# A change to a kernel

A Trainium2 kernel in Tile. Each change is traced through the code before it is run; then its result is given, and at the end why.

## The inputs

From the reference program:

~~~python
D_MODEL = 1024
BATCH = 1
SEQ = 512
DEPTH = 2
GRID_W = 64
CTX_LEN = 256
N_EVEN = (DEPTH + 1) // 2
N_ODD = DEPTH // 2
EPS = 1e-6
FOURIER_GROUPS = 4
FOURIER_GROUP_DIM = 128
FOURIER_WIDTH = FOURIER_GROUPS * FOURIER_GROUP_DIM
CONV_GROUPS = 4
CONV_WIDTH = 512
CONV_K = 3
EVEN_IN = FOURIER_WIDTH + 3 * CONV_WIDTH
EVEN_OUT = FOURIER_WIDTH + CONV_WIDTH
N_HEADS = 16
N_KV_HEADS = 4
GQA_GROUP = N_HEADS // N_KV_HEADS
HEAD_DIM = 64
Q_DIM = N_HEADS * HEAD_DIM
KV_DIM = N_KV_HEADS * HEAD_DIM
QKV_OUT = Q_DIM + 2 * KV_DIM
WINDOW = 128
ATT_BLOCK = 128
ROPE_BASE = 10000.0
ROPE_PAIRS_PER_AXIS = HEAD_DIM // 4
NEG_INF = -1e30
N_GROUPS = 4
EXPERTS_PER_GROUP = 8
N_EXPERTS = N_GROUPS * EXPERTS_PER_GROUP
TOP_K = 2
D_FF_EXPERT = 512
MOE_BLOCK = 128
kernel_name = "hybrid_fourier_conv_swa_hmoe_dit"
_drawn_inputs = setup_inputs
def setup_inputs(seed: int = 0) -> dict:
    key = jax.random.key(seed)
    ks = jax.random.split(key, 24)
    D = D_MODEL
    def nrm(k, shape, s):
        return jax.random.normal(k, shape, jnp.float32) * s
    return {
        "x": nrm(ks[0], (BATCH, SEQ, D), 1.0),
        "c": nrm(ks[1], (BATCH, D), 1.0),
        "ctx": nrm(ks[2], (BATCH, CTX_LEN, D), 1.0),
        "c_ctx": nrm(ks[3], (D,), 1.0),
        "w_mod": nrm(ks[4], (DEPTH, D, 6 * D), 0.5 * D ** -0.5),
        "b_mod": nrm(ks[5], (DEPTH, 6 * D), 0.01),
        "norm_mix_g": 1.0 + nrm(ks[6], (DEPTH, D), 0.02),
        "norm_ffn_g": 1.0 + nrm(ks[7], (DEPTH, D), 0.02),
        "w_in_even": nrm(ks[8], (N_EVEN, D, EVEN_IN), D ** -0.5),
        "conv_w": nrm(ks[9], (N_EVEN, CONV_K, CONV_WIDTH), CONV_K ** -0.5),
        "w_out_even": nrm(ks[10], (N_EVEN, EVEN_OUT, D), EVEN_OUT ** -0.5),
        "w_qkv": nrm(ks[11], (N_ODD, D, QKV_OUT), D ** -0.5),
        "q_norm_g": 1.0 + nrm(ks[12], (N_ODD, HEAD_DIM), 0.02),
        "k_norm_g": 1.0 + nrm(ks[13], (N_ODD, HEAD_DIM), 0.02),
        "sink_logit": nrm(ks[14], (N_ODD, N_HEADS), 1.0),
        "w_o": nrm(ks[15], (N_ODD, Q_DIM, D), Q_DIM ** -0.5),
        "w_router_g": nrm(ks[16], (DEPTH, D, N_GROUPS), D ** -0.5),
        "b_router_g": nrm(ks[17], (DEPTH, N_GROUPS), 0.01),
        "w_router_e": nrm(ks[18], (DEPTH, D, N_EXPERTS), D ** -0.5),
        "b_router_e": nrm(ks[19], (DEPTH, N_EXPERTS), 0.01),
        "w1": nrm(ks[20], (DEPTH, N_EXPERTS, D, D_FF_EXPERT), D ** -0.5),
        "w3": nrm(ks[21], (DEPTH, N_EXPERTS, D, D_FF_EXPERT), D ** -0.5),
        "w2": nrm(ks[22], (DEPTH, N_EXPERTS, D_FF_EXPERT, D), D_FF_EXPERT ** -0.5),
    }
def setup_inputs(seed=0):
    import zlib
    import numpy as np
    out = dict(_drawn_inputs(seed))
    spreads = {}
    factors = {'ctx': 2.875,
     'b_mod': 2.83,
     'norm_mix_g': 3.422,
     'norm_ffn_g': 3.579,
     'q_norm_g': 23.656,
     'k_norm_g': 22.098,
     'sink_logit': 8.0,
     'b_router_g': 31.098,
     'b_router_e': 7.757}
    for name, (base, spread) in spreads.items():
        noise = np.random.default_rng([zlib.crc32(name.encode()), seed]).standard_normal(out[name].shape)
        drawn = base * np.exp(spread * noise) if base else spread * noise
        out[name] = __import__('jax').numpy.asarray(drawn.astype(out[name].dtype))
    for name, factor in factors.items():
        out[name] = (out[name] * factor).astype(out[name].dtype)
    return out
~~~

## The kernel

This version passes the check below. Parts that the changes do not touch are left out, as marked.

~~~python
import math
from contextlib import contextmanager
import numpy as np
import concourse.bass as bass
import concourse.tile as tile
from concourse import mybir
from concourse.bass import ds
F32 = mybir.dt.float32
F32R = mybir.dt.float32r
BF = mybir.dt.bfloat16
I32 = mybir.dt.int32
AF = mybir.ActivationFunctionType
# ... lines 13 to 16 left out
D = 1024
# ... lines 18 to 33 left out
def host_constants():
    c = np.zeros((128, NCST), np.float32)
    def put(n, v):
        a, b = CST[n]
        c[:, a:b] = v
    p = np.arange(128)
    put("ident", np.eye(128))
    put("iota", p[None, :])
    put("pcol", p[:, None])
    put("gw", np.arange(4, 0, -1)[None, :])
    put("ew", np.arange(8, 0, -1)[None, :])
    put("blk", (np.arange(6) + 1)[None, :])
    def dft(n, scale):
        a = 2 * np.pi * (np.outer(np.arange(n), np.arange(n)) % n) / n
        return np.cos(a) * scale, np.sin(a) * scale
    def radix(n, r, scale):
        k = np.arange(128)[:, None, None] * (r * np.arange(128)[None, None, :] + np.arange(r)[None, :, None]) % n
        t = 2 * np.pi * k / n
        return np.ascontiguousarray(np.stack([np.cos(t) * scale, -np.sin(t) * scale], 2).reshape(128, -1)).astype(np.float32)
# ... lines 53 to 70 left out
def body(tc, I, out, upto=None, dbg=None):
    nc = tc.nc
    V, S, G, T, Y = nc.vector, nc.scalar, nc.gpsimd, nc.tensor, nc.sync
    def pool(name, bufs=1, side="left", space=None):
        kw = dict(name=name, bufs=bufs, reuse_waits="tile")
        if space is None:
            kw["side"] = side
        else:
            kw["space"] = space
        g = tc.tile_pool(**kw)
        p = g.__enter__()
        p_close[id(p)] = g
        return p
    p_close = {}
    @contextmanager
    def in_order(*engines, chain=None):
        bb = nc.cur_bb.bb
        n0 = len(bb.instructions)
        yield
        prev = {} if chain is None else chain
        for i in bb.instructions[n0:]:
            if i.engine in engines:
                if i.engine in prev:
                    tc.add_manual_dep(i, prev[i.engine], mybir.DependencyInfo(mybir.DependencyClass.NoSync, mybir.DependencyReason.DATA), reason="order")
                prev[i.engine] = i.name
    def close(*ps):
        for p in ps:
            p_close.pop(id(p)).__exit__(None, None, None)
# ... lines 99 to 101 left out
    small = pool("small", 2)
# ... lines 103 to 119 left out
    epst = stat.tile([128, 1], F32, name="epst")
    V.memset(epst, EPS)
    rsq = stat.tile([128, 2, 4], F32, name="rsq")
    def slot(i, shape, dt=F32):
        return R0.tile(shape, dt, name=f"w{i}")
    def rstd_steps(ss, n, div, bias=None, out=None):
        v = small.tile([128, n], F32, name=f"rv{n}")
        V.tensor_scalar(v, ss, 1.0 / div, EPS if bias is None else bias, op0=ALU.mult, op1=ALU.add)
        s = small.tile([128, n], F32, name=f"rs{n}")
        S.activation(s, ss, AF.Sqrt, bias=epst if bias is None else bias, scale=1.0 / div)
        yield
        r = small.tile([128, n], F32, name=f"rr{n}")
        V.reciprocal(r, s)
        t = small.tile([128, n], F32, name=f"rt{n}")
        V.scalar_tensor_tensor(t, r, -0.5, r, op0=ALU.mult, op1=ALU.mult)
        V.tensor_mul(t, t, v)
        r2 = small.tile([128, n], F32, name=f"rq{n}") if out is None else out
# ... lines 137 to 140 left out
    def rows_and_logits(m, xm, hq, a2, b2, ws, crow, route, h2dst, wk, psum):
# ... lines 142 to 144 left out
        ss = small.tile([128, 1], F32, name="ss")
        if last:
            s0 = small.tile([128, 1], F32, name="s0")
            r0 = small.tile([128, 1], F32, name="rb")
            S.activation(h2[:, 0:512], xm[:, 0:512], AF.Square, accum_out=s0)
            V.tensor_scalar(r0, s0, 1.0 / D, EPS, op0=ALU.mult, op1=ALU.add)
            if not parts:
                G.tensor_mul(h2[:, 0:512], xm[:, 0:512], a2[:, 0:512])
            yield
        hT = wk.tile([128, 8, 128], F32, name="hT")
        for hf in range(2):
# ... lines 156 to 158 left out
            S.copy(hT[:, hf * 4:hf * 4 + 4, :], p)
# ... lines 160 to 164 left out
        else:
            S.activation(h2, xm, AF.Square, accum_out=ss)
            if not parts:
                G.tensor_mul(h2, xm, a2)
            r = rstd_of(ss, 1, D)
        if parts:
            hi, lo = h2dst[m]
            S.activation(hi, xm, AF.Copy, scale=r)
# ... lines 173 to 176 left out
            else:
                route.lower.append(rest)
        else:
            V.scalar_tensor_tensor(h2, h2, r, b2, op0=ALU.mult, op1=ALU.add)
            route.wrote = (S if last else G).dma_start(h2dst[m * 128:(m + 1) * 128, :], h2)
# ... lines 182 to 189 left out
        def f(shape, dt=F32):
            n = math.prod(shape[1:])
            w = n if dt in (F32, I32) else (n + 1) // 2
            r = next(r for r in room if r[1] + w <= r[0].shape[1])
            v = r[0][0:shape[0], r[1]:r[1] + w]
            r[1] += w
            if dt != F32:
                v = v.bitcast(dt)[:, 0:n]
            if len(shape) > 2:
                ax = "abcd"[:len(shape) - 1]
                v = v.rearrange(f"p ({' '.join(ax)}) -> p {' '.join(ax)}", **dict(zip(ax[1:], shape[2:])))
            return v
# ... lines 202 to 206 left out
    class Route:
        def __init__(self, NT, tb, t, psum, acc, spill, quads=0):
# ... lines 209 to 212 left out
            self.lower = []
# ... lines 214 to 322 left out
        def rest(self, psum):
# ... lines 324 to 443 left out
            tot = t([128, 1])
            V.tensor_reduce(tot, lim, axis=AX.X, op=ALU.add)
            V.tensor_copy(tb["tot"], tot)
# ... lines 447 to 490 left out
    def overflow(layer, NT, tb, wt, w7, w8, mps, near, n_it):
        with tc.If(n_it > 0):
# ... lines 493 to 499 left out
            with tc.For_i(0, n_it, 1) as it:
# ... lines 501 to 524 left out
                else:
# ... lines 526 to 536 left out
                    G.indirect_dma_start(out=xo, out_offset=None, in_=h2_d, in_offset=bass.IndirectOffsetOnAxis(ap=gi[:, 0:1], axis=0),
# ... lines 538 to 569 left out
                for m in range(NT):
# ... lines 571 to 576 left out
                    for hf in range(2):
# ... lines 578 to 581 left out
                        V.tensor_add(near["x1"][m][:, hs], near["x1"][m][:, hs], tmp)
# ... lines 583 to 588 left out
    def tc_value(ap, lo, hi):
        return nc.values_load(ap, min_val=lo, max_val=hi, skip_runtime_bounds_check_because="bounded by the shapes")
    def moe(layer, NT, tb, ring, mp, mps, near):
# ... lines 592 to 605 left out
        after = dict(zip(order, order[1:]))
# ... lines 607 to 613 left out
        for i in range(len(at), 3 * NE):
            at.append(at[i - nslot])
        def fill(n=nslot):
            if near["spill"] or not loaded[0]:
                load(n)
            else:
                with in_order(mybir.EngineType.SP, chain=loads):
                    load(n)
        def load(n):
            while queue:
# ... lines 624 to 634 left out
                for ab in pair:
                    name, t = names[j][ab], ring[at[i + ab % 2]]
                    if wn == "w2" and j == last:
                        w = src[wn][layer, name].rearrange("o (p k) f -> (o p) k f", p=128)
                        v = t.rearrange("p (k f) -> p k f", k=4)
                        for h, a, b in ((0, 0, 4), (1, 0, 2), (1, 2, 4)) if NT == 4 else ((0, 0, 4), (1, 0, 4)):
                            hs = slice(h * 512, h * 512 + 512)
                            todo.append((h * 4 + a, v[:, a:b, hs], w[:, a:b, hs]))
                    else:
                        w = src[wn][layer, name].rearrange("o (p k) f -> (o p) (k f)", p=128)
                        for a, b in ((0, 4), (4, 6), (6, 8)) if wn == "w3" and j == last and NT == 4 else ((0, 4), (4, 8)):
                            todo.append((a, t[:, a * 512:b * 512], w[:, a * 512:b * 512]))
# ... lines 647 to 649 left out
                for _, t, w in todo:
                    issued.append(Y.dma_start(t, w).ins)
                    if j == last or 12 < len(issued) <= 24:
                        tc.add_manual_dep(issued[-1], issued[-2].name,
                                          mybir.DependencyInfo(mybir.DependencyClass.NoSync, mybir.DependencyReason.DATA), reason="order")
                    if len(issued) in near["held"]:
                        tc.add_manual_dep(issued[-1], near["held"][len(issued)].ins.name,
                                          mybir.DependencyInfo(mybir.DependencyClass.Sync, mybir.DependencyReason.DATA), reason="pace")
                    if 2 < len(issued) <= (14 if near["spill"] else 8):
                        tc.add_manual_dep(issued[-1], issued[-3].name,
                                          mybir.DependencyInfo(mybir.DependencyClass.Sync, mybir.DependencyReason.DATA), reason="pace")
        X, OT, Yr = {}, {}, {}
        def gather(j):
            return G.indirect_dma_start(out=near["xg"], out_offset=None, in_=h2_d,
# ... lines 664 to 669 left out
        def tokens_slots(j):
# ... lines 671 to 674 left out
            S.copy(oh, p)
            return oh
        def take(oh, hf):
            if near["h2"]:
# ... lines 679 to 684 left out
                S.copy(near["xr"][:, hf * 512:hf * 512 + 512], p)
            return near["xr" if near["h2"] else "xg"].rearrange("t (p k) -> t k p", k=8)
        def turn(j, xr, hf):
# ... lines 688 to 693 left out
            else:
                S.copy(X[j][:, hf * 4:hf * 4 + 4, :], p)
        def modulate(out, p, k):
            return S.activation(out, p, AF.Identity, bias=near["md"][:, 0, k:k + 1], scale=near["md"][:, 1, k:k + 1])
        def rows(j, hf, py_, between=lambda: None):
            ys = py_[hf]
            hs = slice(hf * 512, hf * 512 + 512)
            if split(j):
                yc = mp.tile([128, 512], F32, name="sg", bufs=2)
                V.scalar_tensor_tensor(yc, py_[0], near["gsc"][:, j + hf:j + hf + 1], near["grow"][1][:, hs], op0=ALU.mult, op1=ALU.mult)
                ys = py_[1 - hf]
                V.scalar_tensor_tensor(ys, py_[0], tb["gs"][:, j + hf:j + hf + 1], near["grow"][0][:, hs], op0=ALU.mult, op1=ALU.mult)
                V.tensor_add(ys, ys, yc)
            elif NT > 4:
                yc = mp.tile([128, 512], F32, name="sg", bufs=2)
                V.scalar_tensor_tensor(yc, ys, near["gsc"][:, j:j + 1], near["grow"][1][:, hs], op0=ALU.mult, op1=ALU.mult)
                V.scalar_tensor_tensor(ys, ys, tb["gs"][:, j:j + 1], near["grow"][0][:, hs], op0=ALU.mult, op1=ALU.mult)
                V.tensor_add(ys, ys, yc)
            elif j == last:
                Yr[j, hf] = [mp.tile([128, 512], F32, name="sg", bufs=2)]
                V.scalar_tensor_tensor(Yr[j, hf][0], ys, tb["gs"][:, j:j + 1], near["grow"][0][:, hs], op0=ALU.mult, op1=ALU.mult)
                return between()
            else:
                V.scalar_tensor_tensor(ys, ys, tb["gs"][:, j:j + 1], near["grow"][0][:, hs], op0=ALU.mult, op1=ALU.mult)
            Yr[j, hf] = [mp.tile([128, 512], F32R, name=f"y{hf}{i}", bufs=2 if both else 1) for i in range(2)]
            hi = S.copy(Yr[j, hf][0], ys)
            between()
            V.tensor_sub(Yr[j, hf][1], ys, Yr[j, hf][0].bitcast(F32))
            return hi
        def add(js, hf, m):
            xs = near["x1"][m][:, hf * 512:hf * 512 + 512]
            p = mps.tile([128, 512], F32, name="cp", bufs=2)
            js = js if isinstance(js, tuple) else (js,)
            for n, j in enumerate(js):
                for i, y in enumerate(Yr[j, hf]):
                    ot = OT[j][:, m * 128:(m + 1) * 128]
                    T.matmul(p, ot if len(Yr[j, hf]) > 1 else ot.bitcast(F32), y, start=n == 0 and i == 0, stop=n == len(js) - 1 and y is Yr[j, hf][-1])
            return V.tensor_add(xs, xs, p)
        both = NT > 4
        n_it = []
        PE = mybir.EngineType.PE
        chain = {}
# ... lines 736 to 744 left out
        def beyond():
            free = [ring[i] for i in at[3 * NE - nslot:3 * NE - 2]]
            overflow(layer, NT, tb, free[:4], *free[4:], mps, near, n_it[0] if n_it else tc_value(tb["tot"][0:1, 0:1], 0, 12))
            chain.clear()
# ... lines 749 to 752 left out
        def step(n):
            js = steps[n]
            j, end = js[0], n + 1 == len(steps)
            nj = None if end else steps[n + 1][0]
            ne = len(members(j))
            sl = 128 // ne
            H, P1, HT = {}, {}, {}
            banks = ("yp", "p") if any(len(x) > 1 for x in steps[:n]) else ("p", "yp")
            todo = [] if end and near["late"] else due(end)
            if near["late"]:
# ... lines 763 to 769 stand in the diff
                        issued.append(d.ins)
            def adds(k):
                for _ in range(min(k, len(todo))):
                    add(*todo.pop(0))
            with in_order(PE, chain=chain):
                for i, wn in enumerate(("w1", "w3")):
                    for b in js:
                        if b != j and i == 0:
                            X[b] = mp.tile([128, 8, 128], F32, name="xt", bufs=2 if both else 1)
# ... lines 779 to 794 left out
                        if i == 0:
                            H[b] = mp.tile([128, 512], F32, name="sg", bufs=2)[:, cs]
                            si = S.activation(H[b], ps[:, cs], AF.Silu)
# ... lines 798 to 805 left out
            if end and near["late"]:
                return last_step(j, H[j], P1[j], banks)
            for b in js:
                hm = V.tensor_mul(H[b], H[b], P1[b])
            if near["late"] and n == len(steps) - 2:
                near["late"].gains(hm.ins)
            with in_order(PE, chain=chain):
                def middle(b):
                    nk = 2 if split(b) else 4
                    hv = H[b].rearrange("t (p k) -> t k p", k=nk)
# ... lines 816 to 819 left out
                    S.copy(HT[b][:, 0:nk], p[:, 0:nk])
# ... lines 821 to 848 left out
                for b in js:
# ... lines 850 to 854 left out
                    for c, (hf, q) in enumerate([] if split(b) else [(h, k) for h in range(2) for k in range(4)] if end
# ... lines 856 to 860 left out
                        if end and not near["late"]:
                            if c == 3:
                                rows(j, 0, py_)
# ... lines 864 to 870 left out
                    if not end:
                        for hf in range(2):
                            rows(b, hf, py_)
                            left[hf].append(b)
# ... lines 875 to 879 left out
        def last_step(j, H, P1, banks):
            L_, D_ = near["late"], mybir.EngineType
            f = near["xg"]
            acc, hv = {}, H.rearrange("t (p k) -> t k p", k=4)
            def part(m, hf, js, place=None, stop=False):
                if place:
                    acc[m, hf] = mps.tile([128, 512], F32, name=place, bufs=2 if place == "cp" else 1)
                ys = [(x, y) for x in js for y in Yr[x, hf]]
                for c, (x, y) in enumerate(ys):
                    T.matmul(acc[m, hf], OT[x][:, m * 128:(m + 1) * 128], y, start=bool(place) and c == 0, stop=stop and c == len(ys) - 1)
            def put(m, hf):
                xs = near["x1"][m][:, hf * 512:hf * 512 + 512]
                near["done"] = V.tensor_add(xs, xs, acc[m, hf])
            def whole(m, hf):
                part(m, hf, left[hf] + [j], "cp", True)
                put(m, hf)
# ... lines 896 to 900 left out
            def scaled_rows(hf):
                V.tensor_mul(py_[hf], py_[hf], f[:, hf * 512:hf * 512 + 512])
                S.copy(Yr[j, hf][0], py_[hf])
            def lower(hf):
                V.tensor_sub(Yr[j, hf][1], py_[hf], Yr[j, hf][0].bitcast(F32))
            with in_order(D_.DVE, D_.Activation, chain=chain):
                V.tensor_scalar(f, near["grow"][0], tb["gs"][:, j:j + 1], None, op0=ALU.mult)
                V.scalar_tensor_tensor(f, near["grow"][1], near["gsc"][:, j:j + 1], f, op0=ALU.mult, op1=ALU.add)
# ... lines 909 to 921 stand in the diff
                for q in range(4):
                    T.transpose(p[:, q, :], hv[:, q, :], ident)
                HT = mp.tile([128, 4, 128], F32, name="ht", bufs=2)
                S.copy(HT, p)
# ... lines 926 to 971 stand in the diff
                near["held"].update({i: gather(0) for i in (13,)})
            one_hot(0)
            if near["h2"]:
                for f in near["lower"]:
                    lo = f()
                    tc.add_manual_dep(lo.ins, near["mark"].ins.name,
                                      mybir.DependencyInfo(mybir.DependencyClass.NoSync, mybir.DependencyReason.DATA), reason="order")
                    near["mark"] = lo
            with in_order(mybir.EngineType.PE, chain=near["chain"]):
# ... lines 981 to 991 left out
            with tc.issue_after(near["mark"].ins):
# ... lines 993 to 996 left out
            with in_order(mybir.EngineType.PE, mybir.EngineType.DVE):
                if not near["late"]:
                    rows(last, 1, py_, lambda: [near["done"](m, 0, add(last, 0, m)) for m in range(2, NT)])
# ... lines 1000 to 1004 left out
    fdp = pool("fdp")
    sil = fdp.tile([128, 8, 32], F32, name="sil")
    G.memset(sil, 0.0)
    craw = fdp.tile([128, 2, 8], F32, name="craw")
# ... lines 1009 to 1011 left out
    bm = fdp.tile([128, 512], F32, name="bm")
    G.memset(bm, 0.0)
    class ModFeed:
        def __init__(self, groups, psum_tile, whole=True):
            self.whole = whole
# ... lines 1017 to 1020 left out
        def load(self, i):
            if self.ld < len(self.todo):
# ... lines 1023 to 1025 left out
                for h in ((0, 1), (1, 2)) if self.whole and self.ld == 3 else ((0, 2),):
                    r = (Y if self.ld < 4 or not self.whole else G).dma_start(w[:, h[0]:h[1]], src[:, h[0]:h[1]])
                self.wt[self.ld] = (w, i)
                self.ld += 1
                return r.ins
        def step(self, again=-1):
# ... lines 1032 to 1036 left out
            if q == 0:
                bsrc = I["b_mod"][l, g * 2048:(g + 1) * 2048].rearrange("(q n) -> q n", q=4)
                for s in range(2):
                    G.dma_start(bm[s:128:32, :], bsrc)
            first, last = (q == 0, q == 3) if self.whole else (True, True)
# ... lines 1042 to 1048 left out
            if again is not None:
# ... lines 1050 to 1052 left out
            if q == 3:
                for s in range(2):
                    G.dma_start(mod_d[l, s, g * 2048:(g + 1) * 2048].rearrange("(q n) -> q n", q=4), bm[s:128:32, :])
    class SumFeed:
# ... lines 1057 to 1067 left out
        def tile(self):
            self.at += 1
            return self.rooms[self.at % len(self.rooms)].tile([128, D], F32, name="mw", bufs=2)
        def load(self):
            if self.ld < len(self.todo):
                v, k = self.todo[self.ld]
                self.ld += 1
                self.w.append(self.tile())
                G.dma_start(self.w[-1], I["w_mod"][self.layer].rearrange("(p k) n -> p k n", k=8)[:, k, v * D:(v + 1) * D])
# ... lines 1077 to 1090 left out
        def finish(self, v):
            ps, b = psB([128, 512]), self.tile()
            rows = b[0:64:32, 0:512]
            G.dma_start(rows, I["b_mod"][self.layer, v * D:(v + 1) * D].rearrange("(q n) -> q n", q=2))
# ... lines 1095 to 1098 left out
            G.dma_start(mod_d[self.layer, 0, v * D:(v + 1) * D].rearrange("(q n) -> q n", q=2), rows)
    xsrc = [I["x"][0, m * 128:(m + 1) * 128, :] for m in range(4)] + [I["ctx"][0, m * 128:(m + 1) * 128, :] for m in range(2)]
    pp = pool("ps0", space=PSUM)
    def psA(shape):
        return pp.tile(shape, F32, name="A", bufs=2)
# ... lines 1104 to 1113 left out
    def load_x():
        if len(xts) < 6:
            xts.append(st.tile([128, D], F32, name="xt", bufs=4))
            queue.append(Y.dma_start(xts[-1], xsrc[len(xts) - 1]).ins)
# ... lines 1118 to 1121 left out
    for i in range(2):
        queue.append(feed.load(i))
# ... lines 1124 to 1129 left out
    for m in range(6):
        xt = xts[m]
        ss = small.tile([128, 1], F32, name="ss")
        S.activation(psA([128, D]), xt, AF.Square, accum_out=ss)
# ... lines 1134 to 1137 left out
        for hf in range(2):
# ... lines 1139 to 1141 left out
            if hf:
                S.copy(dst[:, hf * 4:hf * 4 + 4, c0:c0 + 128], p)
# ... lines 1144 to 1147 left out
        if m == 1:
            load_x()
            load_x()
            for i in range(2, 4):
                queue.append(feed.load(i))
            for a, b in zip(queue, queue[1:]):
                tc.add_manual_dep(b, a.name, mybir.DependencyInfo(mybir.DependencyClass.NoSync, mybir.DependencyReason.DATA), reason="order")
    for i in range(2):
        feed.step(None)
    wraw = slot(0, [128, 8, 512])
    for c0, c1 in ((0, 128), (128, 512)):
        Y.dma_start(wraw[:, :, c0:c1], wv[:, :, c0:c1])
# ... lines 1160 to 1164 left out
    p = psA([64, 8, 128])
# ... lines 1166 to 1175 left out
    def split_pre(g):
        w = wraw[:, :, g * 128:(g + 1) * 128]
        S.copy(wpre[:, g, 0], w)
        (V if g else G).tensor_sub(wpre[:, g, 1], w, wpre[:, g, 0].bitcast(F32))
    for s, xn in ((0, xnl), (1, xnc)):
        if s == 0:
            split_pre(0)
        for k in range(8):
            E = G if s or k > 4 else V
            if s == 0 and k > 4:
                V.tensor_scalar(hhi[s][:, k, :], xn[:, k, :], A1[:, s, k:k + 1], AB[:, s, 0, k:k + 1], op0=ALU.mult, op1=ALU.add)
            else:
                mm["hi", s, k] = S.activation(hhi[s][:, k, :], xn[:, k, :], AF.Identity, bias=AB[:, s, 0, k:k + 1], scale=A1[:, s, k:k + 1])
            E.tensor_scalar(xn[:, k, :], xn[:, k, :], A1[:, s, k:k + 1], AB[:, s, 0, k:k + 1], op0=ALU.mult, op1=ALU.add)
            E.tensor_sub(hlo[s][:, k, :], xn[:, k, :], hhi[s][:, k, :].bitcast(F32))
    close(st)
    ym = [R1a.tile([128, 2, 8, 256], F32R, name=f"r{i}") for i in range(2)]
    def put_y(g, pieces):
        if len(ym) == 2:
            ym.append(R1a.tile([128, 2, 8, 256], F32R, name="r2"))
        for i, v in enumerate(pieces):
            S.copy(ym[i][:, 0, g, :], v)
# ... lines 1198 to 1217 left out
    def proj_pre():
        ps = [psA([128, L + LC]) for _ in range(2)]
        for s in range(2):
            for g in range(2):
                if s == 0 and g == 1:
                    with tc.issue_after(mm["hi", 0, 4].ins):
# ... lines 1224 to 1228 left out
            if s == 0:
                with tc.issue_after(mm["last"].ins):
                    feed.step()
        return ps
    def proj(wr):
        ps = psA([128, L + LC])
        for kh in range(2):
            w = wr(kh * 4)
            whi = tp.tile([128, 4, 128], F32R, name="whi", bufs=3)
            S.copy(whi, w)
# ... lines 1239 to 1246 left out
    def four_a(g):
        ps = pre[g] if g < 2 else proj(lambda k0: wraw[:, k0:k0 + 4, g * 128:(g + 1) * 128])
        aT = tp.tile([128, L + LC + 4], F32, name="t3", bufs=2)
        S.copy(aT[:, 0:L + LC], ps)
        return aT
    def four_b(g, aT):
        U = fp.tile([128, 6, 256], F32, name="U")
        for mm in range(3):
# ... lines 1255 to 1258 left out
            S.copy(U[:, 2 * mm:2 * mm + 2, :], p)
# ... lines 1260 to 1275 left out
        ps = psA([128, L + LC])
# ... lines 1277 to 1286 left out
    for g in range(4):
        aT = four_a(g)
        if g:
            with tc.issue_after(mm["last"].ins):
                feed.step()
        if g == 0:
            with tc.issue_after(mm["last"].ins):
                sums = SumFeed(1, (2, 3, 4, 5), sp)
        if prev is not None:
# ... lines 1296 to 1304 left out
    def router_loads(layer, t, E, places):
# ... lines 1306 to 1313 left out
        for s_, place in enumerate(places):
            md.append(place.rearrange("p (a k) -> p a k", a=2))
# ... lines 1316 to 1319 left out
    for j in range(4):
        wr4 = wconv[j]
        pc = proj(lambda k0: wr4[:, k0:k0 + 4, 1, :])
        if prev is not None:
            four_b(3, prev)
            prev = None
            close(fp)
# ... lines 1327 to 1332 left out
        S.copy(csb[:, 0:L + LC], pc)
# ... lines 1334 to 1336 left out
        if j == 2:
            wout = load_wout(0, 3)
            whl0 = [slot(2, [128, 8, 512], F32R)]
            for k in range(8):
                S.copy(whl0[0][:, k, :], wout[:, k, :])
            rw0 = fdp.tile([128, 512], F32, name="bm")
            rw0 = router_loads(0, rw0, G, [rw0[:, 336:352], rw0[:, 352:368]])
# ... lines 1344 to 1347 left out
        S.activation(z[:, 1:1 + N2], u[:, 1:1 + N2], AF.Copy, scale=cw[:, 1, j:j + 1])
# ... lines 1349 to 1353 left out
        if j == 3:
            whl0.append(slot(1, [128, 8, 512], F32R))
# ... lines 1356 to 1362 left out
    close(cp, tp, sp, hp)
    def mixer_out(layer, NT, lhs, raws, whls, x1, psA, psB, hq, rq, mk_route, h2dst, mdp, rw=None):
        if rw is None:
# ... lines 1366 to 1383 left out
        for hf in range(2):
            wraw, whl = raws(hf), whls[hf]
            for j in range(8 if wraw is not None else 0):
                S.copy(whl[0][:, j, :], wraw[:, j, :])
                V.tensor_sub(whl[1][:, j, :], wraw[:, j, :], whl[0][:, j, :].bitcast(F32))
            rl = {}
            def tile(m):
                nonlocal gr, a2, b2, gfr, route
                s = 0 if m < 4 else 1
                if m in (0, 4):
                    gr = row(rq, "gr", mod_d[layer, s, 2 * D + hf * 512:2 * D + hf * 512 + 512], Y if hf or layer else G, bufs=2)
                    if hf and NT > 4:
                        E = G if m else Y
                        if m:
                            a2 = gfr
                        else:
                            a2 = row(hq, "a2", mod_d[layer, s, 4 * D:5 * D], E)
                            gfr = row(rq, "gfr", I["norm_ffn_g"][layer])
                            V.scalar_tensor_tensor(a2, a2, 1.0, gfr, op0=ALU.add, op1=ALU.mult)
                            t = row(hq, "h2", mod_d[layer, 1, 4 * D:5 * D], bufs=3)
                            V.scalar_tensor_tensor(gfr, t, 1.0, gfr, op0=ALU.add, op1=ALU.mult)
                        b2 = row(hq, "b2", mod_d[layer, s, 3 * D:4 * D], E)
                    if not hf:
                        router(s)
                if hf:
                    if m == 0:
                        route = mk_route()
                    rl[m] = rows_and_logits(m, x1[m], hq, a2, b2, ws[s], crow[s], route, h2dst, rq, psB)
                    if m == NT - 1:
                        next(rl[m])
                ps = psA([128, 512])
                for j in range(8):
                    if j == 4:
                        yield
                    for i, (a, b) in enumerate(((0, 0), (1, 0), (0, 1))):
                        T.matmul(ps, lhs(m, a, j), whl[b][:, j, :], start=j == 0 and i == 0, stop=j == 7 and i == 2)
                if layer == 0 and hf == 0 and m < 2:
                    feed.step()
                hs = slice(hf * 512, hf * 512 + 512)
                V.tensor_mul(ps, ps, gr)
                V.tensor_add(x1[m][:, hs], x1[m][:, hs], ps)
                yield
# ... lines 1426 to 1430 left out
            PE, DVE = mybir.EngineType.PE, mybir.EngineType.DVE
            chain = {}
            going = []
            for m in range(NT):
                with in_order(*((PE, DVE) if m else (PE,)), chain=chain):
# ... lines 1436 to 1440 left out
                    going = [g for g in going if next(g, 0) is None]
                    if m > 0:
                        next(rl[m - 1])
                    for a, b in zip(cuts, cuts[1:]):
                        if b == m:
                            going.append(route.tiles(a, b))
                            next(going[-1])
            with in_order(PE, DVE, chain=chain):
                next(rl[m])
                going = [g for g in going if next(g, 0) is None]
                next(rl[m])
                going.append(route.tiles(cuts[-2], NT))
# ... lines 1453 to 1455 left out
        route.md, route.chain = mds[0], chain
# ... lines 1457 to 1459 left out
    tb = {"gate": lst.tile([128, 2, 6], F32, name="gate"), "pos": lst.tile([128, 12], F32, name="pos"),
          "tok": lst.tile([128, 17], F32, name="tok"), "gs": lst.tile([128, 18], F32, name="gs"),
          "gi": lst.tile([128, 17], I32, name="gi"), "even": lst.tile([1, 16], I32, name="even"), "odd": lst.tile([1, 16], I32, name="odd"),
          "tot": lst.tile([128, 1], I32, name="tot")}
    x1p = pool("x1p", side="right")
    x1 = [x1p.tile([128, D], F32, name=f"x{m}") for m in range(6)]
# ... lines 1466 to 1468 left out
    for m in range(6):
        Y.dma_start(x1[m], xsrc[m])
    rt0 = []
    def mk_route0():
        rt0.append(slot(0, [128, 4096]))
        return Route(6, tb, carve(rt0[0]), psB, lambda sh: pp.tile(sh, F32, name="M", bufs=1), 1)
    route = mixer_out(0, 6, lambda m, a, j: ym[m // 2][:, a, j, (m % 2) * 128:(m % 2) * 128 + 128],
                      lambda hf: load_wout(1, 0) if hf else None, [whl0, [R1b.tile([128, 8, 512], F32R, name=f"r{i}") for i in (3, 4)]],
                      x1, psA, psB, hq, rq, mk_route0, h2_d, rq, rw0)
    close(rq, hq, pp)
# ... lines 1479 to 1494 left out
    def shifted(mp, tb, n, m):
        r = [tb["tok"]]
        for i in range(1, n):
            r.append(mp.tile([128, 17], F32, name=f"tok{i}"))
# ... lines 1499 to 1507 left out
    def split_to(wraw, whi, wlo, E, ks=range(8)):
        for k in ks:
            S.copy(whi[:, k, :], wraw[:, k, :])
            E.tensor_sub(wlo[:, k, :], wraw[:, k, :], whi[:, k, :].bitcast(F32))
        return [(whi[:, k, :], wlo[:, k, :]) for k in range(8)]
    wkv = []
    wraw = r0.rearrange("p (k n) -> p k n", k=8)
    class Late:
# ... lines 1516 to 1519 left out
        def gains(self, ins):
            bb = nc.cur_bb.bb
            n0 = len(bb.instructions)
            gains()
            tc.add_manual_dep(bb.instructions[n0], ins.name, mybir.DependencyInfo(mybir.DependencyClass.NoSync, mybir.DependencyReason.DATA), reason="order")
        def weights(self):
            return [Y.dma_start(wraw[:, h * 4:h * 4 + 4], qkv[:, h * 4:h * 4 + 4, 1024:1536]) for h in range(2)]
        def cast(self, a, b):
            if not a:
                wkv.append((slot(1, [128, 8, 512], F32R), slot(2, [128, 8, 512], F32R)))
# ... lines 1530 to 1539 stand in the diff
            V.tensor_scalar(rsq[:, m, 2:3], rsq[:, m, 0:1], 1.0 / D, EPS, op0=ALU.mult, op1=ALU.add)
# ... lines 1541 to 1547 stand in the diff
    hfs = []
    scaled = []
    def modulated(m, xn, hf_, psum):
        s = 0 if m < 4 else 1
        xv = xn.rearrange("t (p k) -> t k p", k=8)
        for hf in range(2):
            p = psum([128, 4, 128])
            for q in range(4):
                T.transpose(p[:, q, :], xv[:, hf * 4 + q, :], ident)
            for q in range(4):
                k = hf * 4 + q
                if hf:
                    scaled.append(S.activation(hf_[:, k, :], p[:, q, :], AF.Identity, bias=AB[:, s, 0, k:k + 1], scale=A1[:, s, k:k + 1]))
                else:
                    V.tensor_scalar(hf_[:, k, :], p[:, q, :], A1[:, s, k:k + 1], AB[:, s, 0, k:k + 1], op0=ALU.mult, op1=ALU.add)
    near = {"chain": route.chain, "quads": 0, "late": Late(), "h2": None, "spill": 1, "x1": x1, "xg": mx_[:, 0, :], "grow": [mx_[:, 1, :], mx_[:, 2, :]],
            "iota": slots_iota(mp)}
    G.memset(near["xg"], 0.0)
# ... lines 1566 to 1588 left out
        for i in range(1, 3):
            V.tensor_scalar(near["tok"][i][:, FIXED:17], tb["tok"][:, FIXED:17], -256.0 * i, None, op0=ALU.add)
    run(rest0)
    close(mps, R1b, R1a, mp)
    pp = pool("ps1", space=PSUM)
    kvp = pool("kvp")
    ap_ = pool("att")
    ro = pool("ro")
    rot = ro.tile([128, 2, 4, 2, 64], F32, name="rot")
# ... lines 1598 to 1603 stand in the diff
        w = slot(i, [128, 8, 512])
        Y.dma_start(w, qkv[:, :, c0:c0 + 512])
        return w
    def split_w(wraw):
        lo, hi = [[wp.tile([128, 640], F32R, name="P", bufs=16)[:, 0:512] for _ in range(8)] for _ in range(2)]
        for k in range(8):
            S.copy(hi[k], wraw[:, k, :])
        for k in range(8):
            V.tensor_sub(lo[k], wraw[:, k, :], hi[k].bitcast(F32))
        return list(zip(hi, lo))
# ... lines 1614 to 1620 stand in the diff
        return pp.tile(shape, F32, name="B", bufs=3)
    def qk_norm_rope(ps, nh, a, m, wk, rope, dst):
        n = nh * 64
        sq = wk.tile([128, n], F32, name="sq")
        S.activation(sq, ps, AF.Square)
        ss = small.tile([128, nh], F32, name=f"ss{nh}")
        V.tensor_reduce(ss, sq.rearrange("p (h d) -> p h d", d=64), axis=AX.X, op=ALU.add)
        r = rstd_of(ss, nh, 64)
        o = wk.tile([128, n], F32, name="qo")
        ov = o.rearrange("p (h d) -> p h d", d=64)
        pv = ps.rearrange("p (h d) -> p h d", d=64)
        if rope:
# ... lines 1633 to 1639 left out
            G.tensor_add(o, o, t)
# ... lines 1641 to 1643 left out
        S.copy(dst[:, :, 0].bitcast(F32R), dst[:, :, 1])
        (G if nh == 8 and m < 2 else V).tensor_sub(dst[:, :, 1], dst[:, :, 1], dst[:, :, 0])
    def toks(m):
        return (0, slice(m * 128, (m + 1) * 128)) if m < 4 else (1, slice((m - 4) * 128, (m - 3) * 128))
    def proj_qkv(m, whl, order):
        ps = psA([128, 512])
        st, ms = toks(m)
        for i, (h, b) in enumerate(order((hhi, 0), (hlo, 0), (hhi, 1))):
            for k in range(8):
                T.matmul(ps, h[st][:, k, ms], whl[k][b], start=k == 0 and i == 0, stop=k == 7 and i == 2)
        return ps
    def st_norm(m):
        if m < 2:
            hf_ = hfs[m]
        else:
            xn = cb.tile([128, D], F32, name="xn", bufs=2)
            ss = small.tile([128, 1], F32, name="ss")
            S.activation(xn, x1[m], AF.Square, accum_out=ss)
            S.activation(xn, x1[m], AF.Copy, scale=rstd_of(ss, 1, D))
            hf_ = cb.tile([128, 8, 128], F32, name="hf")
            modulated(m, xn, hf_, psB)
        st, ms = toks(m)
        hi = S.copy(hhi[st][:, :, ms], hf_)
        if m == 0:
            tc.add_manual_dep(scaled[4].ins, hi.ins.name, mybir.DependencyInfo(mybir.DependencyClass.NoSync, mybir.DependencyReason.DATA), reason="order")
        (G if m else V).tensor_sub(hlo[st][:, :, ms], hf_, hhi[st][:, :, ms].bitcast(F32))
# ... lines 1670 to 1676 stand in the diff
            qk_norm_rope(ps[:, 0:256], 4, 1, m, wk, m < 4, kk)
            kro[m] = kk
        if m < 5:
            after(cb)
        else:
            late_kv.append(after)
    def st_kt(m):
        ms = slice(m * 128, (m + 1) * 128)
        for part in range(2):
            p = psB([64, 4, 128])
            for g in range(4):
                T.transpose(p[:, g, :], kro[m][:, g, part], ident)
# ... lines 1689 to 1702 stand in the diff
    wp = pool("wp1", side="right")
    wq = {}
    qro = {}
    def st_q(G_, m):
        if m == 0:
            raw = raw0 if G_ == 0 else load_qkv(G_ * 512, 3)
            wq[G_] = split_to(raw, slot(1, [128, 8, 512], F32R), slot(2, [128, 8, 512], F32R), V) if G_ else split_w(raw)
            qS.append(slot(3 * G_, [128, 8, L], F32R))
            while late_kv:
                late_kv.pop(0)(qp)
        ps = proj_qkv(m, wq[G_], lambda *a: a)
# ... lines 1714 to 1716 left out
    def st_qt(G_, m):
        for hf in range(2):
# ... lines 1719 to 1721 left out
            (S.copy if hf else V.tensor_copy)(qS[G_][:, hf * 4:hf * 4 + 4, m * 128:(m + 1) * 128], p)
    band = ap_.tile([128, 640], F32, name="band")
# ... lines 1724 to 1727 left out
    sink = ap_.tile([128, 16], F32, name="sink")
    Y.dma_start(sink, brow(I["sink_logit"][0]))
    nsink = ap_.tile([128, 16], F32, name="nsink")
# ... lines 1731 to 1738 left out
    def s_begin(n):
        nm = small.tile([128, 8], F32, name="nm")
        ls = small.tile([128, 8], F32, name="ls")
        st_[n] = [[], nm, ls, None, None]
    def s_head(n, c):
# ... lines 1744 to 1746 left out
        P = wp.tile([128, 640], F32, name="P", bufs=16)
        Ps.append(P)
        ps = psA([128, 1024]) if n else psB([128, 512])
        for o0, k0, w in pieces:
            for part in range(2):
                T.matmul(ps[:, o0:o0 + w], qS[G_][:, c, b * 128:(b + 1) * 128], kS[part][:, 2 * G_ + c // 4, k0:k0 + w],
                         start=part == 0, stop=part == 1)
        w = len(kt) * 128
        hd = G_ * 8 + c
        V.tensor_tensor_reduce(out=ps[:, 0:w], in0=ps[:, 0:w], in1=bnd, op0=ALU.add, op1=ALU.min,
                               scale=1.0, scalar=nsink[:, hd:hd + 1], accum_out=nm[:, c:c + 1])
        S.activation(P[:, 0:w], ps[:, 0:w], AF.Exp, bias=nm[:, c:c + 1], scale=-1.0, accum_out=ls[:, c:c + 1])
    for i in range(8):
        st_q(i // 4, i % 4)
        if i < 2:
            st_kt(4 + i)
# ... lines 1763 to 1768 left out
    close(qp)
    ohi, olo = [hpl.tile([128, 8, L], F32R, name=n) for n in ("hhi", "hlo")]
    av = slot(1, [128, 8, 512])
    def s_end(n):
        G_ = n // 4
        nm, ls = st_[n][1:3]
        es = small.tile([128, 8], F32, name="es")
# ... lines 1776 to 1782 left out
    def pv_tile(n, t):
# ... lines 1784 to 1790 left out
        for gl in range(2):
# ... lines 1792 to 1796 left out
            (V.tensor_copy if gl and t % 2 else S.copy)(d, p.rearrange("p i q -> p (i q)"))
            pt.append(d)
        st_[n].append(pt)
    def pv_mm(n, t):
# ... lines 1801 to 1806 left out
        for gl in range(2):
            T.matmul(po[gl * 64:gl * 64 + 64, :], vts[kt[t]][:, (2 * G_ + gl) * 64:(2 * G_ + gl) * 64 + 64], pt[gl],
                     start=t == 0, stop=t == nk - 1)
    scale = {}
    def pv_scale(n):
# ... lines 1812 to 1817 left out
        scale[n] = av[:, 4 + n % 2]
        S.copy(scale[n], p.rearrange("p i q -> p (i q)"))
    def pv_end(n):
        G_, b = divmod(n, 4)
        po, o = st_[n][3], scale[n]
# ... lines 1823 to 1825 left out
        S.copy(hs, ov)
        V.tensor_sub(olo[:, G_ * 4:G_ * 4 + 4, b * 128:(b + 1) * 128], ov, hs.bitcast(F32))
    s_end(0)
    with in_order(mybir.EngineType.PE):
        for n in range(1, 9):
# ... lines 1831 to 1833 left out
                for c in (((0, 1), (2, 3), (4, 5), (6, 7), ()) if n % 4 < 2 else ((0, 1), (2,), (3, 4), (5,), (6, 7)))[i] if n < 8 else ():
                    s_head(n, c)
                if n == 1 and i < 2:
                    st_qt(1, 2 + i)
                pv_tile(n - 1, i)
                pv_mm(n - 1, i - 1)
                if i == 0:
                    pv_scale(n - 1)
            pv_mm(n - 1, 4)
# ... lines 1843 to 1849 stand in the diff
        for gl in range(2):
            for G_ in range(2):
                Y.dma_start(t[gl * 64:gl * 64 + 64, G_ * 4:G_ * 4 + 4, :], wov[gl, :, G_, :, hf * 512:(hf + 1) * 512])
        return t
    R1 = pool("R1")
    h2p = pool("h2p", side="right")
    h2hi = h2p.tile([128, 2, D], F32R, name="h2hi")
    h2lo = R1.tile([128, 4, D], F32R, name="r2")
# ... lines 1858 to 1861 left out
    def mk_route1():
        rt1.append(slot(1, [128, 4096]))
        return Route(4, tb, carve(rt1[0]), psB, lambda sh: pp.tile(sh, F32, name="O", bufs=1), 0, QUADS)
    route = mixer_out(1, 4, lambda m, a, j: (olo if a else ohi)[:, j, m * 128:(m + 1) * 128],
                      lambda hf: load_wo(hf, 1 if hf else 2), [[R1.tile([128, 8, 512], F32R, name=f"r{i}") for i in (0, 1)]] * 2,
                      x1, psA, psB, hq, rq, mk_route1, h2s, R1)
    close(rq, hq, pp)
# ... lines 1869 to 1872 left out
    def store(m, hf, _):
        hs = slice(hf * 512, hf * 512 + 512)
        Y.dma_start(out[0, m * 128:(m + 1) * 128, hs], x1[m][:, hs])
    near = {"chain": route.chain, "quads": QUADS, "done": store, "late": None, "held": {}, "h2": h2s, "md": route.md, "lower": route.lower, "spill": 0, "x1": x1, "grow": [mp.tile([128, D], F32, name="grow")], "iota": slots_iota(mp)}
# ... lines 1877 to 1885 left out
    close(mps, R1, mp, h2p, hpl, x1p, lst, R0, small, stat)
# ... lines 1887 to 1894 left out
    data = {n: np.ascontiguousarray(inputs[n]) for n in _INS}
# ... lines 1896 to 1904 left out
~~~

## The check

Each version is built for the chip and then run in the instruction-level simulator with its race detector on. The run must end, and the outputs must be finite and agree with the reference within bounds. A version can fail by a data race, a semaphore race, a deadlock, NaN or inf, wrong values, a read of memory that it has not written, or a refusal by the build. The simulator fills memory that was never written with NaN and refuses most reads of bytes that still belong to an earlier tile. Tile gives a tile its slot at its first write; tiles of one tag take their slots in the order in which the code first writes them, while other ready work may be reordered; a deadlock over slots is found when the kernel is built.

## Change 1, to the kernel above

~~~diff
--- before.py
+++ after.py
@@ -763,7 +763,8 @@
                 if n == len(steps) - 8:
                     near["late"].loads()
                 if n == len(steps) - 2:
-                    n_it.append(tc_value(tb["tot"][0:1, 0:1], 0, 12))
+                    with in_order(PE, mybir.EngineType.DVE, chain=chain):
+                        n_it.append(tc_value(tb["tot"][0:1, 0:1], 0, 12))
                 if end:
                     for d in near["late"].weights():
                         tc.add_manual_dep(d.ins, issued[-1].name, mybir.DependencyInfo(mybir.DependencyClass.NoSync, mybir.DependencyReason.DATA), reason="order")
@@ -909,13 +910,13 @@
                 OT[j] = mp.tile([128, D], F32R, name="xt", bufs=2)
                 for h in range(NT // 2):
                     V.tensor_scalar(OT[j][:, h * 256:h * 256 + 256], near["iota"], near["tok"][h][:, j:j + 1], None, op0=ALU.is_equal)
-                S.activation(small.tile([128, 1], F32, name="rs1"), H[:, 0:1], AF.Sqrt, bias=epst, scale=0.0)
                 V.tensor_mul(H, H, P1)
             beyond()
             y0 = mp.tile([128, 2, 512], F32R, name="xt", bufs=2)
             Yr[j, 0] = [y0[:, 0], y0[:, 1]]
             Yr[j, 1] = [mp.tile([128, 512], F32R, name=f"y1{i}", bufs=2) for i in range(2)]
             with in_order(D_.PE, D_.DVE, D_.Activation, D_.Pool):
+                S.activation(small.tile([128, 1], F32, name="rs1"), epst, AF.Sqrt)
                 part(0, 0, left[0], "cp")
                 part(0, 1, left[1], "cp")
                 p = mps.tile([128, 4, 128], F32, name="tp", bufs=2)
@@ -926,46 +927,45 @@
                 part(1, 0, left[0], banks[0] + "0")
                 py_ = [mps.tile([128, 512], F32, name=f"{banks[1]}{i}") for i in range(2)]
                 down(0)
-                L_.cast(0, 2)
                 scaled_rows(0)
                 part(1, 1, left[1], banks[0] + "1")
                 down(1)
-                L_.cast(2, 4)
-                L_.lower(0, 4)
                 lower(0)
+                scaled_rows(1)
+                L_.cast(0, 4)
                 part(0, 0, [j], stop=True)
-                scaled_rows(1)
                 put(0, 0)
                 L_.square(0, 0)
-                L_.cast(4, 6)
+                lower(1)
+                part(0, 1, [j], stop=True)
                 part(1, 0, [j], stop=True)
-                lower(1)
+                part(1, 1, [j], stop=True)
+                put(0, 1)
+                L_.square(0, 1)
+                L_.bias(0)
                 put(1, 0)
                 L_.square(1, 0)
-                part(0, 1, [j], stop=True)
-                put(0, 1)
-                L_.square(0, 1)
-                part(1, 1, [j], stop=True)
-                L_.bias(0)
                 L_.step(0)
                 put(1, 1)
-                whole(2, 0)
                 L_.square(1, 1)
                 L_.step(0)
+                L_.rows(0)
                 L_.bias(1)
                 L_.step(1)
-                L_.rows(0)
-                whole(2, 1)
+                whole(2, 0)
                 L_.step(1)
                 L_.rows(1)
-                L_.cast(6, 8)
-                L_.lower(4, 8)
+                L_.lower(0, 8)
+                whole(2, 1)
                 whole(3, 0)
                 whole(3, 1)
                 L_.first(0)
-                for m, hf in ((4, 0), (4, 1), (5, 0), (5, 1)):
-                    whole(m, hf)
+                L_.cast(4, 8)
+                whole(4, 0)
+                whole(4, 1)
                 L_.first(1)
+                whole(5, 0)
+                whole(5, 1)
         def run(rest):
             X[0] = mp.tile([128, 8, 128], F32, name="xt", bufs=2 if both else 1)
             if not near["h2"]:
@@ -1530,10 +1530,12 @@
                 self.xn, self.hf = near["grow"], [mx_[:, 3], near["xg"]]
                 self.steps = [rstd_steps(rsq[:, m, 1:2], 1, D, rsq[:, m, 2:3], rsq[:, m, 3:4]) for m in range(2)]
             for k in range(a, b):
-                S.copy(wkv[0][0][:, k, :], wraw[:, k, :])
+                (S.copy if a else G.tensor_copy)(wkv[0][0][:, k, :], wraw[:, k, :])
         def lower(self, a, b):
             for k in range(a, b):
-                G.tensor_sub(wkv[0][1][:, k, :], wraw[:, k, :], wkv[0][0][:, k, :].bitcast(F32))
+                sub = G.tensor_sub(wkv[0][1][:, k, :], wraw[:, k, :], wkv[0][0][:, k, :].bitcast(F32))
+                if not k:
+                    tc.add_manual_dep(sub.ins, self.scaled.name, mybir.DependencyInfo(mybir.DependencyClass.Sync, mybir.DependencyReason.DATA), reason="pace")
         def square(self, m, hf):
             S.activation(mp.tile([128, 512], F32, name="sg", bufs=2), x1[m][:, hf * 512:hf * 512 + 512], AF.Square, accum_out=rsq[:, m, hf:hf + 1])
         def bias(self, m):
@@ -1541,7 +1543,7 @@
         def step(self, m):
             next(self.steps[m])
         def rows(self, m):
-            S.activation(self.xn[m], x1[m], AF.Copy, scale=rsq[:, m, 3:4])
+            self.scaled = S.activation(self.xn[m], x1[m], AF.Copy, scale=rsq[:, m, 3:4]).ins
         def first(self, m):
             hfs.append(self.hf[m].rearrange("p (k t) -> p k t", k=8))
             modulated(m, self.xn[m], hfs[m], lambda shape: mps.tile(shape, F32, name="tp", bufs=2))
@@ -1598,6 +1600,7 @@
     gqk = ro.tile([128, 2, 64], F32, name="gqk")
     with tc.issue_after(near["done"].ins):
         rotary()
+    vp = pool("vp")
     cb = pool("cb")
     hpl = pool("hpl", side="right")
     def load_qkv(c0, i):
@@ -1614,7 +1617,7 @@
     hhi = [hpl.tile([128, 8, L], F32R, name="hhi")]
     hlo = [hpl.tile([128, 8, L], F32R, name="hlo")]
     kS = [kvp.tile([128, 4, L + LC], F32R, name=f"kS{i}") for i in range(2)]
-    vts = [kvp.tile([128, 256], F32, name=f"v{m}") for m in range(6)]
+    vts = [vp.tile([128, 256], F32, name=f"v{m}") for m in range(6)]
     def psA(shape):
         return pp.tile(shape, F32, name="A", bufs=2)
     def psB(shape):
@@ -1670,7 +1673,12 @@
     kro = {}
     late_kv = []
     def st_kv(m):
-        ps = proj_qkv(m, [(wkv[0][0][:, k, :], wkv[0][1][:, k, :]) for k in range(8)], lambda a, b, c: (a, c, b) if m else (a, b, c))
+        if m == 0:
+            ps = psA([128, 512])
+            for k in range(8):
+                T.matmul(ps, hfs[0][:, k, :], wraw[:, k, :], start=k == 0, stop=k == 7)
+        else:
+            ps = proj_qkv(m, [(wkv[0][0][:, k, :], wkv[0][1][:, k, :]) for k in range(8)], lambda a, b, c: (a, c, b) if m else (a, b, c))
         def after(wk):
             S.copy(vts[m], ps[:, 256:512])
             kk = cb.tile([128, 4, 2, 64], F32, name="kk", bufs=2) if m < 4 else x1p.tile([128, 8, 2, 64], F32, name=f"x{m}")[:, 0:4]
@@ -1689,14 +1697,16 @@
             S.copy(kS[part][0:64, :, ms], p)
             (V.tensor_copy)(kS[part][64:128, :, ms], p)
     raw0 = load_qkv(0, 3)
+    chain = {}
     for i in range(8):
         if i == 4:
             hc = slot(0, [128, 2, 8, LC], F32R)
             hhi.append(hc[:, 0])
             hlo.append(hc[:, 1])
-        for f, d in ((st_norm, 0), (st_kv, 1), (st_kt, 3)):
-            if 0 <= i - d < (4 if f is st_kt else 6):
-                f(i - d)
+        with in_order(mybir.EngineType.PE, chain=chain):
+            for f, d in ((st_norm, 0), (st_kv, 1), (st_kt, 3)):
+                if 0 <= i - d < (4 if f is st_kt else 6):
+                    f(i - d)
     close(cb)
     qS = []
     qp = pool("qp")
@@ -1843,7 +1853,7 @@
             pv_end(n - 1)
             if n < 8:
                 s_end(n)
-    close(wp, ro, ap_, kvp, fdp)
+    close(wp, vp, ro, ap_, kvp, fdp)
     wov = I["w_o"][0].rearrange("(G gl i d) n -> gl d G i n", G=2, gl=2, i=4)
     def load_wo(hf, i):
         t = slot(i, [128, 8, 512])
~~~

### Trace

1. The diff in order.
   - Hunk 1: `n_it.append(tc_value(...))` goes inside `in_order(PE, DVE, chain=chain)`.
   - Hunk 2: the Sqrt that warms the table moves into the ordered block after `beyond()` and now reads `epst`. The calls of `last_step` are rearranged, touching tags `cp`, `tp`, `sg`, `{banks}0/1`, `y1i`, `rs1` and the tiles `wkv[0][0]`, `wkv[0][1]`.
   - Hunk 3: `cast` uses GpSimd when `a` is 0. `lower` gives its k=0 subtraction a Sync dependency on `self.scaled`.
   - Hunk 4: `rows` stores its instruction in `self.scaled`.
   - Hunks 5, 6 and 9: a pool `vp` holds `vts`, and the close list names it.
   - Hunk 7: `st_kv(0)` multiplies `hfs[0]` by `wraw` directly in fp32.
   - Hunk 8: a PE chain is put around `st_norm`, `st_kv` and `st_kt`.

2. Hunk 1. `in_order` links only instructions whose engine is PE or DVE, each to the one traced before it. `chain[PE]` already names an earlier matmul or transpose. The value load comes after everything it is linked to, and it reads `tb["tot"]`, written by `V.tensor_copy(tb["tot"], tot)` in the route. Does `chain` then hold a stale name across the `If`? `beyond()` ends in `chain.clear()`, and the ordered block after it passes no chain. Every edge points backwards in the trace, so no cycle arises here.

3. The warm-up Sqrt. It reads `epst`, written by `V.memset(epst, EPS)`, and writes a `small` tile of tag `rs1`, which has two slots. `rstd_steps` with n=1 also writes `rs1`. The first writes run: warm-up slot 0, step(0) slot 1, step(1) slot 0 again. The warm-up tile has no reader, so slot 0 is free once that activation ends. This closes.

4. PSUM order in `last_step`. `cp` has two slots: (0,0) and (0,1) take them. `whole(2, 0)` needs the slot of (0,0), whose last access is `put(0, 0)`, traced before it. `whole(2, 1)` needs that of (0,1), freed by `put(0, 1)`, also earlier. `whole(3, 0)` follows the put of (2,0). Groups (1,0) and (1,1) sit in `banks[0]+"0"` and `"1"`, and the closing matmuls of all four early groups continue groups opened earlier. Each group's tile fills a bank of its own, so no `first_mm` clears another's bits. This closes.

5. Rows of the last expert. `scaled_rows(1)` follows `down(1)` and writes `Yr[j, 1][0]`. `lower(1)` then writes `Yr[j, 1][1]`, and `part(0, 1, [j], stop=True)` comes after both. For half 0, `scaled_rows(0)` and `lower(0)` precede `part(0, 0, [j], stop=True)`. `f` is `near["xg"]`. It is last read by `scaled_rows(1)`, and `first(1)` rewrites it as `self.hf[1]` long after. This closes.

6. Statistics. `self.steps` is made in `cast` when `not a`, so `cast(0, 4)` must come before the first `L_.step(0)`; it does. `bias(0)` follows `square(0, 0)` and `square(0, 1)`. `bias(1)` follows `square(1, 0)` and `square(1, 1)`. `step` is called twice for each m, as before, and each `rows(m)` follows the second step of its m. This closes.

7. The weight split, with k by hand.
   - `L_.cast(0, 4)`: a=0, so `wkv` gets its two slot tiles, and `G.tensor_copy` writes `wkv[0][0][:, k, :]` for k = 0, 1, 2, 3. Source and destination are in SBUF, which GpSimd may access.
   - `L_.rows(1)`: `self.scaled` becomes the second Copy activation.
   - `L_.lower(0, 8)`: k = 0 waits on `self.scaled`, then k = 0..7 each run `G.tensor_sub(wkv[0][1][:, k, :], wraw[:, k, :], wkv[0][0][:, k, :].bitcast(F32))`.
   - `whole(2, 1)`, `whole(3, 0)`, `whole(3, 1)`, `L_.first(0)`.
   - `L_.cast(4, 8)`: `S.copy` writes `wkv[0][0][:, k, :]` for k = 4..7.

   Who writes `wkv[0][0][:, 4, :]` before the read at k=4 in `lower(0, 8)`? The tile comes from `slot(1, [128, 8, 512], F32R)` inside `cast(0, 4)`, and only k = 0..3 have been written. No other printed line writes `wkv[0][0]`.

8. Could scheduling put the later copies first? Dependencies follow trace order. The read at k=4 comes first and the write second, so the write is the one that waits. The `in_order` block also covers Pool and Activation. The Sync edge to `self.scaled` delays k=0 only until `rows(1)`, which has no tie to `cast(4, 8)`. The copies of k = 4..7 follow `first(0)` on ScalarE, later still in trace order. So the read precedes the write on every schedule.

   In the version before, `cast(4, 6)` and `cast(6, 8)` both came before `lower(4, 8)`. That order is what the change breaks.

9. What do the bytes hold? Slot 1 of `R0` served earlier tiles, such as `whl0.append(slot(1, [128, 8, 512], F32R))`. 4 × 512 × 4 = 8192 bytes per partition, k = 4..7 of the new tile, still carry an older tile's contents, while the new tile has written only the first 8192. The simulator refuses this read of bytes that belong to an earlier tile. Were the refusal absent, `wkv[0][1]` would hold `wraw` minus foreign data, and `proj_qkv` for m ≥ 1 would give wrong K and V.

10. Is there a deadlock ahead of that read? `lower(0, 8)` waits on `rows(1)`, which waits on step(1), `square(1, 1)` and `put(1, 1)`. All are traced earlier and none needs `lower`. `cast(4, 8)` waits on `lower` only as a write after a read. There is no cycle.

11. `st_kv(0)`. Both operands are F32: `hfs[0][:, k, :]` is [128, 128] and `wraw[:, k, :]` is [128, 512], giving one full bank of fp32. `wraw` is the view of `r0`, whose allocation is left out, and `st_kv(0)` runs at i = 1. The allocation of `mx_`, under `hfs[0]`, is left out. No fault shows in the printed lines.

12. Pools. The left side is entered as `kvp`, `att`, `ro`, `vp`, `cb`. `cb` closes, `qp` opens and closes, then `close(wp, vp, ro, ap_, kvp, fdp)` unwinds in reverse, with `wp` on the right. `vts` moves from `kvp` to `vp` at the same size. The PE chain of hunk 8 orders matmuls and transposes as traced, and their producers are traced before them. This closes.

13. Weighing. Steps 2 to 6 and 10 to 12 leave nothing standing. Step 7 gives a certain fault on every schedule: `L_.lower(0, 8)` reads k = 4..7 of `wkv[0][0]` before `L_.cast(4, 8)` writes them. It is met in layer 0's last expert step, before K and V are computed, so wrong values downstream would come only after it. The expected failure is a read of bytes that this tile has not written and that still hold another tile's data.

Verdict before the run: it reads memory that it has not written, or goes out of bounds (chance of passing: 3 in 100).

### Result

The version read memory that it had not written, or went out of bounds.

~~~text
RuntimeError: Attempt to read data for sbuf tensor w1_5954 (id: 476) accessed memory that's potentially conflicting with
  - w1_2786 (line 124, 
~~~

## Trying a fix

Step 7 found this: `w1_5954` fits `wkv[0][0]` from `slot(1, ...)`; `w1_2786` is likely an earlier tile there, and the message is cut after line 124. Each chunk's subtraction must follow its copy, so `lower` is split and its second half follows `cast(4, 8)`.

~~~diff
--- before.py
+++ after.py
@@ -956,5 +956,5 @@
                 L_.step(1)
                 L_.rows(1)
-                L_.lower(0, 8)
+                L_.lower(0, 4)
                 whole(2, 1)
                 whole(3, 0)
@@ -962,4 +962,5 @@
                 L_.first(0)
                 L_.cast(4, 8)
+                L_.lower(4, 8)
                 whole(4, 0)
                 whole(4, 1)
~~~

Chunks 0 to 3 are copied by `cast(0, 4)` and chunks 4 to 7 by `cast(4, 8)`, each before its subtraction. The wait on `self.scaled` still hangs on k = 0. The later GpSimd subtractions wait for ScalarE copies that need nothing from them, so no cycle appears, and no tile is added. What remains is a fault hidden behind this stop, most likely in the new `st_kv(0)` or pool `vp`; none shows in the printed lines. Chance of passing: 88 in 100.

The patched version passed the check.

The pass confirms the order of copy and subtraction in the simulator, though the patched version was not run on a chip. The patch cures the fault: every subtraction now follows its own chunk's copy. It gives up the single run of eight subtractions before `whole(2, 1)`, since four now come after `L_.first(0)`. `st_kv(0)` and `vp` passed with the rest, but no run tested either edit alone.

## Why change 1 failed

The check's statement gives the rule: the simulator refuses most reads of bytes that still belong to an earlier tile. Tile's dependencies follow trace order, so the copies of `L_.cast(4, 8)`, traced later, wait behind the reads of `L_.lower(0, 8)`. A chip would be harmed (not run): the remainders for k = 4..7, which `proj_qkv` uses for every m from 1, would be wrong.

The trace in hindsight. Step 7 decided it, by running k through `cast(0, 4)`, `lower(0, 8)` and `cast(4, 8)`; step 8 closed the scheduling escape. False in step 1: "Hunks 5, 6 and 9: a pool `vp`" miscounts. The diff has ten hunks, the `last_step` edits filling two, so these are 6, 7 and 10. Its later labels slip likewise: "Hunk 3: `cast`" is 4, "Hunk 4: `rows`" is 5, "Hunk 7: `st_kv(0)`" is 8 and "Hunk 8: a PE chain" is 9, which step 12 repeats as "The PE chain of hunk 8". Step 11 rested on left-out lines for `mx_` and for `r0`. The patched version keeps those other edits and passed, which settles what step 11 left open for the simulator only.

To carry over. When the writes or reads of a tile are moved or regrouped into index ranges, list for each range the call that writes it and the call that reads it, in trace order, and check that every index read has been written under that tile first.
